# A change to a kernel

A Trainium2 kernel in Tile. Each change is traced through the code before it is run; then its result is given, and at the end why.

## The inputs

From the reference program:

~~~python
D_MODEL = 2048
BATCH = 1
SEQ = 256
DEPTH = 2
GRID_W = 64
CTX_LEN = 256
HEAD_DIM = 128
N_Q_HEADS = 8
N_KV_HEADS = 2
Q_PER_KV = N_Q_HEADS // N_KV_HEADS
ATTN_W = N_Q_HEADS * HEAD_DIM
KV_W = N_KV_HEADS * HEAD_DIM
Q_BLOCK = 128
ATTN_SCALE = HEAD_DIM ** -0.5
ROPE_THETA = 10000.0
AXIS_DIM = HEAD_DIM // 2
N_FREQ = AXIS_DIM // 2
CONV_CH = 1024
CONV_WIDTH = 31
CHUNK = 128
SGU_W = D_MODEL
SGU_GROUPS = 8
SGU_GW = SGU_W // SGU_GROUPS
EV_SPLITS = [KV_W, 2 * KV_W, 2 * KV_W + ATTN_W, 2 * KV_W + 2 * ATTN_W,
             2 * KV_W + 2 * ATTN_W + 2 * CONV_CH]
EV_IN = 2 * KV_W + 2 * ATTN_W + 3 * CONV_CH
EV_MIX = ATTN_W + CONV_CH
OD_IN = 3 * SGU_W
N_EVEN = (DEPTH + 1) // 2
N_ODD = DEPTH // 2
EPS = 1e-6
kernel_name = "hybrid_gqa_conformer_sgu_prefix_block"
_first_inputs = setup_inputs
_narrow_inputs = setup_inputs
~~~

The reference program's inputs, by name, type and shape:

~~~text
x: float32 [1, 256, 2048]
c: float32 [1, 2048]
ctx: float32 [1, 256, 2048]
c_ctx: float32 [2048]
ada_w: float32 [2, 2048, 6144]
ada_b: float32 [2, 6144]
norm_g: float32 [2, 2048]
ev_w_in: float32 [1, 2048, 5632]
ev_q_norm: float32 [1, 128]
ev_k_norm: float32 [1, 128]
ev_dw_w: float32 [1, 31, 1024]
ev_dw_b: float32 [1, 1024]
ev_ln_g: float32 [1, 1024]
ev_ln_b: float32 [1, 1024]
ev_w_out: float32 [1, 2048, 2048]
od_w_in: float32 [1, 2048, 6144]
od_ln_g: float32 [1, 2048]
od_ln_b: float32 [1, 2048]
od_ws: float32 [1, 8, 128, 128]
od_bs: float32 [1, 8, 128]
od_w_out: float32 [1, 2048, 2048]
final_g: float32 [2048]
~~~

## The kernel

This version passes the check below. Parts that the changes do not touch are left out, as marked.

~~~python
import math
from contextlib import ExitStack, nullcontext
import numpy as np
import concourse.bass as bass
import concourse.tile as tile
from concourse import mybir
from concourse.masks import make_identity
from concourse._compat import with_exitstack
F32 = mybir.dt.float32
F32R = mybir.dt.float32r
AF = mybir.ActivationFunctionType
ALU = mybir.AluOpType
AX = mybir.AxisListType
D = 2048
NKB = 16
T = 256
EPS = 1e-6
HD = 128
NQ = 8
NKV = 2
CW = 31
PAD = 15
SMALL = {}
_off = 0
for _n, _w in (
    ("ada_b", 96), ("norm_g", 32), ("dw_w", 8 * CW), ("dw_b", 8), ("ln_g", 8), ("ln_b", 8),
    ("od_ln_g", 16), ("od_ln_b", 16), ("final_g", 16),
):
    SMALL[_n] = (_off, _w)
    _off += _w
SMALL_W = _off
BANKS = {"acc": "a", "S": "s", "conv": "m", "ada": "m", "cbp": "c"}
BUFS = {'a': 3, 's': 1, 'm': 3, 'c': 1}
ZG = ()
S0 = 3
TL = (1, 0, 2, 2)
L0 = 2
CR = 2
L1 = 2
P2 = 4
NF = 3
HTB = 3
MH = 0
MP = 8
RT = 2
NB = 13
PB = 6
AD = 3
WP = 1
PSC = 1
KVB = 4
ORD = 0
MXP = 0
NL = 80
RW = 10
RS = 4
LA = 12
SA = 4
P0 = 30
P1 = 134
PACE = 1.4
PACEA = 1.25
GROUPS = ((0, 2), (2, 2), (4, 4), (8, 4), (12, 4))
G = len(GROUPS)
KVG = ((), (0,), (1,), (2,), (3,))
KVL = 0
BG = (1,)
G1 = 0
EX = (3, 1, 18, 4, 14, 18)
XTRA = (0, 0, 0, 6, 0)
TSET = ((0, 4096), (0, 5120), (1, 0), (1, 2048), (1, 1024), (1, 3072), (1, 4096), (1, 5120))
NBLK = [(0, kind * D + k0 * 128, n * 128) for k0, n in GROUPS for kind in range(2)]
NOFF, _n = {}, 0
for _l, _c, _w in NBLK:
    NOFF[_l, _c] = _n
    _n += D * _w // (128 * 1024)
@with_exitstack
def backbone_kernel(
    ctx: ExitStack,
    tc: tile.TileContext,
    xT_d: bass.AP,
    cT_d: bass.AP,
    rows_d: bass.AP,
    cs_d: bass.AP,
    ccol_d: bass.AP,
# ... lines 86 to 98 left out
):
    nc = tc.nc
    con = ctx.enter_context(tc.tile_pool(name="con", bufs=1))
    ring = ctx.enter_context(tc.tile_pool(name="ring", bufs=3))
    big = ctx.enter_context(tc.tile_pool(name="big", bufs=NB))
    tmp = ctx.enter_context(tc.tile_pool(name="tmp", bufs=2))
    psum = ctx.enter_context(tc.tile_pool(name="psum", bufs=8, space=bass.MemoryType.PSUM))
    cnt = [0]
    def ld(dst, src):
        i = nc.sync.dma_start(dst, src)
        cnt[0] += 1
        return tc.keep_in_program_order(i) if cnt[0] <= NL else i
    def bank(name):
        tag = BANKS.get(name, "m")
        return psum.tile([128, 512], F32, tag=tag, name=name, bufs=BUFS[tag])
    def s8(name, shape=(8, T), dt=F32):
        return big.tile([128] + list(shape), dt, tag="s8", name=name)
    xh = [s8(f"xT{i}") for i in range(2)]
    ld(xh[0], xT_d[:, 0:8, :])
    ccol = tmp.tile([128, NKB, 32], F32, tag="P", name="ccol", bufs=PB)
    nc.gpsimd.memset(ccol, 0.0)
    cin = con.tile([128, NKB, 2], F32, name="cin")
    ld(cin, ccol_d)
    nc.scalar.activation(ccol[:, :, 0:2], cin, AF.Silu)
    crow = tmp.tile([4, 512], F32, tag="sg", name="crow", bufs=3)
    ld(crow, crow_d)
    nc.scalar.activation(crow, crow, AF.Silu)
    rows = con.tile([10, 128], F32, name="rows")
    ld(rows, rows_d)
    ld(xh[1], xT_d[:, 8:16, :])
    small = con.tile([128, SMALL_W], F32, name="small")
    ld(small, small_d)
    def sm(n, i=0, w=None):
        o, tot = SMALL[n]
        return small[:, o + i : o + i + (tot if w is None else w)]
    ident = con.tile([128, 128], F32, name="ident")
    make_identity(nc, ident)
    onesD = con.tile([128, 32], F32, name="onesD")
    nc.vector.memset(onesD, 1.0 / D)
    onesC = con.tile([128, 32], F32, name="onesC")
    nc.vector.memset(onesC, 1.0 / 1024)
    ones1 = con.tile([128, 128], F32, name="ones1")
    nc.vector.memset(ones1, 1.0)
    epsc = con.tile([128, 1], F32, name="epsc")
    nc.vector.memset(epsc, EPS)
    rowh = con.tile([10, 128], F32R, name="rowh")
    rowl = con.tile([10, 128], F32R, name="rowl")
    nc.vector.tensor_copy(rowh, rows)
    nc.vector.tensor_tensor(out=rowl, in0=rows, in1=rowh.bitcast(F32), op=ALU.subtract)
    sel = con.tile([10, 10], F32R, name="sel")
    nc.vector.tensor_copy(sel, ident[0:10, 0:10])
    def bcast(dst, n, hi=rowh, lo=rowl, k=10):
        nc.tensor.matmul(dst, sel[0:k, n : n + 1].broadcast_to([k, 128]), hi, start=True, stop=False)
        nc.tensor.matmul(dst, sel[0:k, n : n + 1].broadcast_to([k, 128]), lo, start=False, stop=True)
    cb = s8("cb", (2048,))
    crh = tmp.tile([4, 512], F32R, tag="sg", name="crh", bufs=3)
    crl = tmp.tile([4, 512], F32R, tag="sg", name="crl", bufs=3)
    nc.vector.tensor_copy(crh, crow)
    nc.vector.tensor_tensor(out=crl, in0=crow, in1=crh.bitcast(F32), op=ALU.subtract)
    for q in range(4):
        pb = bank("cb_p")
        bcast(pb, q, crh, crl, 4)
        nc.scalar.copy(cb[:, q * 512 : (q + 1) * 512], pb)
    q4 = con.tile([128, 128], F32, name="q4")
    nc.vector.memset(q4, 0.0)
    for g in range(4):
        nc.vector.memset(q4[32 * g : 32 * g + 1, :], 1.0)
    def colsum(p, ones, src, n, tot):
        g = n % 4
        nc.tensor.matmul(p[32 * g : 32 * g + 32, :T], ones, src, start=n < 4, stop=n >= tot - 4, tile_position=(0, 32 * g))
    def colsum_all(p):
        r = tmp.tile([128, T], F32, tag="adar", name="csum", bufs=1)
        nc.scalar.copy(r, p[:, :T])
        o = bank("csum_p")
        nc.tensor.matmul(o[:, :T], q4, r, start=True, stop=True)
        return o
    def colsum_rstd(p):
        r = tmp.tile([128, T], F32, tag="adar", name="csum", bufs=1)
        nc.scalar.copy(r, p[:, :T])
        o = bank("csum_p")
        for c in range(2):
            nc.tensor.matmul(o[:, c : c + 1], r[:, c * 128 : c * 128 + 128], q4[:, 0:1], start=True, stop=True)
        rs = tmp.tile([128, 2], F32, tag="rs", name="rs", bufs=2)
        rsqrt(rs, o[:, 0:2])
        o = bank("csum_b")
        for c in range(2):
            nc.tensor.matmul(o[:, c * 128 : c * 128 + 128], rs[:, c : c + 1].broadcast_to([128, 128]), ident,
                             start=True, stop=True)
        return o[:, :T]
    wrm = con.tile([128, 1], F32, name="wrm")
    def warm(func):
        tc.keep_in_program_order(nc.scalar.activation(wrm, epsc, func))
    def rsqrt(dst, src):
        nc.scalar.activation(dst, src, AF.Sqrt, bias=epsc)
        nc.vector.reciprocal(dst, dst)
    def xb(kb):
        return xh[kb // 8][:, kb % 8, :]
    crit = {}
    def after(key):
        return tc.issue_after(crit[key]) if key in crit else nullcontext()
    modv = [con.tile([128, 3, NKB], F32, name=f"modv{i}") for i in range(2)]
    modc = con.tile([128, 2, NKB], F32, name="modc")
    class Job:
        raw = None
        pool = False
    def adat_pair(l, ca, cb_):
        ja, jb = adat_jobs(l, ca), adat_jobs(l, cb_)
        return [j for u in range(4) for js in (ja, jb) for j in js[4 * u : 4 * u + 4]]
    cbq = {"q": None}
    def cb_part(q):
        if cbq["q"] != q:
            cbq["q"], cbq["t"] = q, bank("cbp")
            nc.vector.tensor_copy(cbq["t"], cb[:, q * 512 : (q + 1) * 512])
    def adat_jobs(l, c0):
        js = []
        n = TSET.index((l, c0))
        res = tmp.tile([128, 8, 4], F32, tag="adat", name="adat", bufs=2)
        order = range(4) if n // 2 % 2 == 0 else range(3, -1, -1)
        for u, q in enumerate(order):
            for t in range(4):
                jb = Job()
                jb.kind = "A"
                def load(jb=jb, t=t, q=q):
                    jb.raw = ring.tile([128, 2, 512], F32, tag="raw", name="traw", bufs=RW)
                    ld(jb.raw, adat_d[n, q, t].rearrange("p (a b) -> p a b", a=2))
# ... lines 224 to 241 left out
    def adan_jobs(l, c0, cw, slot=1):
        js = []
        nk = slot * 1024 // cw
        w = max(128, cw // 4)
        nq = cw // w
        st8 = {}
        for u in range(NKB // nk):
            jb = Job()
            jb.kind = "A"
            def load(jb=jb, u=u):
                if slot == 2:
                    jb.raw = s8("braw", (nk, cw))
                else:
                    jb.raw = ring.tile([128, nk, cw], F32, tag="raw", name="araw", bufs=RW)
                n0 = NOFF[l, c0] + u * slot
                ld(jb.raw.rearrange("p a c -> p (a c)").rearrange("p (s x) -> p s x", s=slot),
                   ada_d[n0 : n0 + slot].rearrange("s p x -> p s x"))
            def mm(jb=jb, u=u):
                if u == 0:
                    st8["p"] = bank("ada")
                for a in range(nk):
                    kb = u * nk + a
                    for q in range(nq):
                        g = q + nq * (kb % (4 // nq))
                        nc.tensor.matmul(st8["p"][32 * g : 32 * g + 32, :w], ccol[:, kb, :],
                                         jb.raw[:, a, q * w : (q + 1) * w], start=kb < 4 // nq, stop=kb >= NKB - 4 // nq,
                                         tile_position=(0, 32 * g))
                if u == NKB // nk - 1:
                    ada_fin(l, c0, cw, st8["p"])
            jb.load, jb.split, jb.mm = load, lambda: None, mm
            js.append(jb)
        return js
    def ada_fin(l, c0, cw, p):
        w = max(128, cw // 4)
        nq, nb = cw // w, w // 128
        r = tmp.tile([128, 256], F32, tag="adar", name="adar", bufs=1)
        nc.scalar.copy(r[:, :w], p[:, :w])
        pt = bank("adat")
# ... lines 280 to 292 left out
    def w_job(src, width, mmf, tot=1024):
        jb = Job()
        jb.kind = "W"
        def load():
            jb.raw = ring.tile([128, tot], F32, tag="raw", name="raw", bufs=RW)
            ld(jb.raw, src)
        def split():
            jb.hi = ring.tile([128, tot // width, width], F32R, tag="whi", name="whi", bufs=RS)
            jb.lo = ring.tile([128, tot // width, width], F32R, tag="wlo", name="wlo", bufs=RS)
            hv = jb.hi.rearrange("p a b -> p (a b)")
            with after("critA"):
                nc.scalar.activation(hv, jb.raw, AF.Copy)
            eng = nc.gpsimd if jb.pool else nc.vector
            with after("crit"):
                eng.tensor_tensor(out=jb.lo.rearrange("p a b -> p (a b)"), in0=jb.raw, in1=hv.bitcast(F32),
                                  op=ALU.subtract)
        jb.load, jb.split, jb.mm = load, split, lambda: mmf(jb)
        return jb
    def w_rows(jobs, src, kbs, h, post):
        accs = {}
        parts = [(kq, [kb % 4 for kb in kbs if kb // 4 == kq]) for kq in sorted({kb // 4 for kb in kbs})]
        for n, (kq, kts) in enumerate(parts):
            def mmf(jb, kq=kq, n=n, kts=kts):
                if n == 0:
                    accs["t"] = bank("acc")
                a = accs["t"]
                for kt in kts:
# ... lines 320 to 329 left out
                if n == len(parts) - 1:
                    post(a)
            jobs.append(w_job(src[kq][:, kts[0] * 256 : (kts[-1] + 1) * 256], 256, mmf, len(kts) * 256))
    def w_cols(jobs, src_f, kbs, hs, post):
        parts = [(kp, [kb % 2 for kb in kbs if kb // 2 == kp]) for kp in sorted({kb // 2 for kb in kbs})]
        accs = {}
        for n, (kp, kts) in enumerate(parts):
            def mmf(jb, kp=kp, n=n, kts=kts):
                if n == 0:
                    for i in range(len(hs)):
                        accs[i] = bank("acc")
                for i, (h, ch) in enumerate(hs):
                    for k, kt in enumerate(kts):
                        hh, hl = h(kp * 2 + kt)
                        sl = slice(ch * 128, ch * 128 + 128)
                        s0 = n == 0 and k == 0
                        s1 = n == len(parts) - 1 and k == len(kts) - 1
# ... lines 347 to 349 left out
                if n == len(parts) - 1:
                    for i in range(len(hs)):
                        post(i, accs[i])
            jobs.append(w_job(src_f(kp)[:, kts[0] * 512 : (kts[-1] + 1) * 512], 512, mmf, len(kts) * 512))
    def hook(fn):
        jb = Job()
        jb.kind = "H"
        jb.load = jb.split = lambda: None
        jb.mm = fn
        return jb
    def rms_rB(src_half, name):
        pr = bank("rms")
        for i in range(2):
            sq = s8("sq")
            nc.scalar.activation(sq, src_half[i], AF.Square)
            if i == 1:
                warm(AF.Sqrt)
            for k in range(8):
                colsum(pr, onesD, sq[:, k, :], i * 8 + k, 16)
        rB = tmp.tile([128, T], F32, tag="rB", name=name, bufs=2)
        nc.scalar.copy(rB, colsum_rstd(pr))
        return rB
    def split_act(src, hi, lo):
        st["critA"] = nc.scalar.activation(hi, src, AF.Copy).ins
        return nc.vector.tensor_tensor(out=lo, in0=src, in1=hi.bitcast(F32), op=ALU.subtract)
    def make_h(src_f, rB, shift, scale, hh, hl, kbs, m=8, rP=None, mh=0):
        prev = None
        for k0 in range(kbs[0], kbs[-1] + 1, 2):
            n = min(2, kbs[-1] + 1 - k0)
            t = tmp.tile([128, 2, T], F32, tag="ht", name="ht", bufs=HTB)
            r = rP if rP is not None and k0 < kbs[0] + MP else rB
            for k in range(n):
                kb = k0 + k
                with tc.issue_after(prev.ins) if prev is not None and k0 <= kbs[0] + mh and k == 0 else nullcontext():
                    prev = nc.vector.scalar_tensor_tensor(out=t[:, k, :], in0=src_f(kb, 1)[:, 0, :], scalar=scale[:, kb : kb + 1],
                                                          in1=r, op0=ALU.mult, op1=ALU.mult)
                hi = hh[:, kb % m, :]
                st["critA"] = nc.scalar.activation(hi, t[:, k, :], AF.Identity, bias=shift[:, kb : kb + 1]).ins
            for k in range(n):
                kb = k0 + k
                hi, lo = hh[:, kb % m, :], hl[:, kb % m, :]
                i = nc.vector.scalar_tensor_tensor(out=lo, in0=t[:, k, :], scalar=shift[:, kb : kb + 1], in1=hi.bitcast(F32),
                                                   op0=ALU.add, op1=ALU.subtract)
            if k0 <= kbs[0] + CR:
                crit["crit"], crit["critA"] = i.ins, st["critA"]
    side = {"attn": [], "conv": []}
    zT = {}
    gaT = s8("gaT")
    gbT = s8("gbT")
    h0 = {}
    at = {}
    cv = {}
    hc = {}
    st = {}
    def stats0():
        with tc.high_priority():
            st["rx"] = rms_rB(xh, "rB0")
    def load_ctx():
        st["cx"] = [s8(f"cT{i}") for i in range(2)]
        for i in range(2):
            ld(st["cx"][i], cT_d[:, i * 8 : (i + 1) * 8, :])
    def statsc():
        st["rc"] = rms_rB(st["cx"], "rBc")
    def prep_x(g):
        k0, n = GROUPS[g]
        if k0 % 4 == 0:
            st["h"] = s8("h0", (2, 4, T), F32R)
        h = st["h"]
        for kb in range(k0, k0 + n):
            h0[kb] = (h[:, 0, kb % 4, :], h[:, 1, kb % 4, :])
        make_h(lambda k, n: xh[k // 8][:, k % 8 : k % 8 + n, :], st["rx"], modv[0][:, 0], modv[0][:, 1], h[:, 0],
               h[:, 1], range(k0, k0 + n), 4)
    def prep_c(kq):
        h = s8("hc", (2, 4, T), F32R)
        for kb in range(kq * 4, kq * 4 + 4):
            hc[kb] = (h[:, 0, kb % 4, :], h[:, 1, kb % 4, :])
        make_h(lambda k, n: st["cx"][k // 8][:, k % 8 : k % 8 + n, :], st["rc"], modc[:, 0], modc[:, 1], h[:, 0], h[:, 1],
               range(kq * 4, kq * 4 + 4), 4)
    def hx(kb):
        return h0[kb]
    def hcx(kb):
        return hc[kb]
    def weave(a, b):
        out, n = [], 0
        for i, x in enumerate(a):
            out.append(x)
            want = (i + 1) * len(b) // len(a) // WP * WP
            out.extend(b[n:want])
            n = want
        return out + b[n:]
    def ada_group(g):
        k0, n = GROUPS[g]
        slot = 2 if g in BG else 1
        return weave(adan_jobs(0, k0 * 128, n * 128, slot), adan_jobs(0, D + k0 * 128, n * 128, slot))
    def part(dst, a, g):
        if g == 0:
            nc.scalar.copy(dst, a)
        else:
            nc.vector.tensor_tensor(out=dst, in0=a, in1=dst, op=ALU.add)
    turns = []
    def two_steps(first, second):
        side["attn"].append(first)
        if turns:
            side["attn"].append(turns.pop(0))
        turns.append(second)
    def kv_part(kqs):
        js = [hook(lambda kq=kq: prep_c(kq)) for kq in kqs]
        last = kqs[-1] == 3
        for cg in range(2):
            accs = {}
            for kq in kqs:
                def mmf(jb, cg=cg, kq=kq, accs=accs):
                    for i, h in enumerate((hx, hcx)):
                        if kq == kqs[0]:
                            accs[i] = bank("acc")
                        for k in range(4):
                            hh, hl = h(kq * 4 + k)
                            for c in range(2):
                                o = accs[i][:, c * 256 : (c + 1) * 256]
                                sl = slice(c * 128, c * 128 + 128)
                                end = kq == kqs[-1] and k == 3
                                nc.tensor.matmul(o, hh[:, sl], jb.hi[:, k, :], start=kq == kqs[0] and k == 0 and c == 0,
                                                 stop=False, skip_group_check=True)
                                nc.tensor.matmul(o, hh[:, sl], jb.lo[:, k, :], start=False, stop=False,
                                                 skip_group_check=True)
                                nc.tensor.matmul(o, hl[:, sl], jb.hi[:, k, :], start=False, stop=end,
                                                 skip_group_check=True)
                        if kq == kqs[-1]:
                            if "kv" not in at:
                                at["kv"] = s8("kv_sb", (4, 512))
                            part(at["kv"][:, 2 * i : 2 * i + 2, cg * 256 : (cg + 1) * 256],
                                 accs[i].rearrange("p (a b) -> p a b", a=2), kqs[0])
                            if cg == 0 and last:
                                for c in (2 * i, 2 * i + 1):
                                    two_steps(lambda c=c: rope_k(c), lambda c=c: turn_k(c))
                js.append(w_job(w_kv[cg, kq], 256, mmf))
        return js
    def q_part():
        js = []
        for cg in range(2):
            def post(i, a, cg=cg):
                if "q" not in at:
                    at["q"] = s8("q_sb", (2, 1024))
                nc.scalar.copy(at["q"][:, i, cg * 512 : (cg + 1) * 512], a)
                two_steps(lambda: rope_q(i, cg), lambda: turn_q(i, cg))
            w_cols(js, lambda kp, cg=cg: w_q[cg, kp], range(16), [(hx, 0), (hx, 1)], post)
        return js
    def z_part(which, g=None):
        js = []
        kbs = range(16) if g is None else range(GROUPS[g][0], sum(GROUPS[g]))
        for i in range(4):
            cg = (0 if which == 0 else 12) + i
            def post(a, i=i):
                if which not in zT:
                    zT[which] = s8(f"z{which}T")
                d = zT[which][:, 2 * i : 2 * i + 2, :].rearrange("p a b -> p (a b)")
                if g is None:
                    nc.scalar.activation(d, a, AF.Silu)
                else:
                    part(d, a, g)
                    if g == G - 1:
                        nc.scalar.activation(d, d, AF.Silu)
            w_rows(js, w_gate[cg], kbs, hx, post)
        return js
    TAPS = [PAD] + [t for t in range(CW) if t != PAD]
    def conv_taps(i, t0, t1):
        if i % 2 == 0 and t0 == 0:
            cv[f"p{i // 2}"] = bank("conv")
        p = cv[f"p{i // 2}"]
        for n in range(t0, t1):
            t = TAPS[n]
            w = sm("dw_w", i * CW + t, 1)
            a, b = max(0, PAD - t), min(T, T + PAD - t)
            o = p[:, (i % 2) * T + a : (i % 2) * T + b]
            y = cv["g"][:, i, a + t - PAD : b + t - PAD]
            if n == 0:
                nc.vector.tensor_scalar(out=o, in0=y, scalar1=w, scalar2=sm("dw_b", i, 1), op0=ALU.mult, op1=ALU.add)
            else:
                nc.vector.scalar_tensor_tensor(out=o, in0=y, scalar=w, in1=o, op0=ALU.mult, op1=ALU.add)
        if i % 2 == 1 and t1 == CW:
            cv["y"] = cv["g"]
            nc.scalar.copy(cv["y"][:, i - 1 : i + 1, :].rearrange("p a b -> p (a b)"), p)
    def conv_stats():
        pm = bank("cmean")
        for b in range(8):
            colsum(pm, onesC, cv["y"][:, b, :], b, 8)
        pm = colsum_all(pm)
        pv = bank("cvar")
        for p in range(4):
            y = cv["y"][:, 2 * p : 2 * p + 2, :]
            nc.vector.tensor_tensor(out=y, in0=y, in1=pm[:, :T].unsqueeze(1).broadcast_to([128, 2, T]),
                                    op=ALU.subtract)
            sq = tmp.tile([128, 2, T], F32, tag="sg", name="csq", bufs=3)
            nc.scalar.activation(sq, y, AF.Square)
            for b in range(2):
                colsum(pv, onesC, sq[:, b, :], 2 * p + b, 8)
        warm(AF.Sqrt)
        cv["r"] = tmp.tile([128, T], F32, tag="rB", name="rBv", bufs=2)
        nc.scalar.copy(cv["r"], colsum_rstd(pv))
        warm(AF.Silu)
        cv["h"] = (s8("mBh", dt=F32R), s8("mBl", dt=F32R))
    def conv_fin(p):
        s = slice(p * 2, p * 2 + 2)
        y = cv["y"][:, s, :]
        nc.vector.tensor_tensor(out=y, in0=y, in1=cv["r"].unsqueeze(1).broadcast_to([128, 2, T]), op=ALU.mult)
        for i in range(p * 2, p * 2 + 2):
            nc.scalar.activation(cv["y"][:, i, :], cv["y"][:, i, :], AF.Silu, bias=sm("ln_b", i, 1),
                                 scale=sm("ln_g", i, 1))
        nc.vector.tensor_tensor(out=y, in0=y, in1=zT[1][:, s, :], op=ALU.mult)
        split_act(y, cv["h"][0][:, s, :], cv["h"][1][:, s, :])
    def glu_part(g):
        js = []
        last = g == G - 1
        kbs = range(GROUPS[g][0], sum(GROUPS[g]))
        for i in range(4):
            da = gaT[:, 2 * i : 2 * i + 2, :].rearrange("p a b -> p (a b)")
            db = gbT[:, 2 * i : 2 * i + 2, :].rearrange("p a b -> p (a b)")
            def post_a(a, i=i, da=da):
                part(da, a, g)
            def post_b(a, i=i, da=da, db=db):
                part(db, a, g)
                if last:
                    cv["g"] = gaT
                    nc.scalar.activation(db, db, AF.Sigmoid)
                    nc.vector.tensor_tensor(out=da, in0=da, in1=db, op=ALU.mult)
                    for b in (2 * i, 2 * i + 1):
                        for t0 in range(0, CW, 4):
                            side["conv"].append(lambda b=b, t0=t0: conv_taps(b, t0, min(CW, t0 + 4)))
            w_rows(js, w_gate[4 + i], kbs, hx, post_a)
            w_rows(js, w_gate[8 + i], kbs, hx, post_b)
        return js
    knb = con.tile([128, 128], F32, name="knb")
    rtab = {}
    def rope_tables():
        cs = tmp.tile([128, 2, 128], F32, tag="sg", name="cs", bufs=3)
        ld(cs, cs_d)
        qnb = tmp.tile([128, 128], F32, tag="sqj", name="qnb", bufs=1)
        for n, dst in enumerate((qnb, knb)):
            pb = bank("qnb_p")
            bcast(pb[:, :128], n)
            nc.scalar.copy(dst, pb[:, :128])
        for nm, g in (("q", qnb), ("k", knb)):
            tt = tmp.tile([128, 2, 4, 64], F32, tag="P", name=f"rt_{nm}", bufs=PB)
            rtab[nm] = tt
            for c in range(2):
                co, si = (cs[:, n, c * 64 : c * 64 + 64] for n in range(2))
                for n, (gg, t) in enumerate(((0, co), (1, si), (0, si), (1, co))):
                    nc.vector.tensor_tensor(out=tt[:, c, n, :], in0=g[:, gg * 64 : gg * 64 + 64], in1=t, op=ALU.mult)
    def rope(dst, src, nm, c, nh):
        def tb(n):
            return rtab[nm][:, c, n : n + 1, :].broadcast_to([128, nh, 64])
        e, o = src[:, :, 0:64], src[:, :, 64:128]
        t1 = tmp.tile([128, nh, 64], F32, tag="rp1", name="rp1", bufs=1)
        t2 = tmp.tile([128, nh, 64], F32, tag="rp2", name="rp2", bufs=1)
        nc.gpsimd.tensor_tensor(out=t1, in0=e, in1=tb(0), op=ALU.mult)
        nc.gpsimd.tensor_tensor(out=t2, in0=o, in1=tb(1), op=ALU.mult)
        nc.gpsimd.tensor_tensor(out=dst[:, :, 0:64], in0=t1, in1=t2, op=ALU.subtract)
        nc.gpsimd.tensor_tensor(out=t1, in0=e, in1=tb(2), op=ALU.mult)
        nc.gpsimd.tensor_tensor(out=t2, in0=o, in1=tb(3), op=ALU.mult)
        nc.gpsimd.tensor_tensor(out=dst[:, :, 64:128], in0=t1, in1=t2, op=ALU.add)
    def head_rstd(src, n, name, mul=None):
        ssq = tmp.tile([128, n], F32, tag=name, name=name, bufs=4)
        for h in range(n):
            junk = tmp.tile([128, 128], F32, tag="sqj", name="sqj", bufs=1)
            nc.scalar.activation(junk, src[:, h * 128 : (h + 1) * 128], AF.Square, scale=HD ** -0.5,
                                 accum_out=ssq[:, h : h + 1])
        rsqrt(ssq, ssq)
        if mul is not None:
            nc.vector.tensor_scalar(out=ssq, in0=ssq, scalar1=mul, scalar2=None, op0=ALU.mult)
        return ssq
    def rope_k(i):
        if "kT" not in at:
            at["kT"] = con.tile([128, NKV, 512], F32, name="kT")
        src = at["kv"][:, i, 0:256]
        r = head_rstd(src, 2, "kss")
        kr = tmp.tile([128, 2, 128], F32, tag="kr", name="kr", bufs=2)
        for h in range(2):
            nc.scalar.activation(at["kv"][:, i, h * 128 : (h + 1) * 128], at["kv"][:, i, h * 128 : (h + 1) * 128],
                                 AF.Copy, scale=r[:, h : h + 1])
        s3 = src.rearrange("p (h d) -> p h d", h=2)
        if i < 2:
            rope(kr, s3, "k", i, 2)
        else:
            nc.gpsimd.tensor_tensor(out=kr, in0=s3, in1=knb.unsqueeze(1).broadcast_to([128, 2, 128]), op=ALU.mult)
        at["kr", i] = kr
    def turn_k(i):
        kr = at.pop(("kr", i))
        pt = bank("ktp")
        for h in range(2):
            nc.tensor.transpose(pt[:, h * 128 : (h + 1) * 128], kr[:, h, :], ident)
        nc.scalar.copy(at["kT"][:, :, i * 128 : (i + 1) * 128], pt[:, :256].rearrange("p (h k) -> p h k", h=2))
    def rope_q(i, cg):
        if "qT" not in at:
            at["qT"] = s8("qT", (NQ, T))
            at["rq"] = {}
        src = at["q"][:, i, cg * 512 : (cg + 1) * 512]
        at["rq"][i, cg] = head_rstd(src, 4, "qss", HD ** -0.5)
        qr = tmp.tile([128, 4, 128], F32, tag="P", name="qr", bufs=PB)
        rope(qr, src.rearrange("p (h d) -> p h d", h=4), "q", i, 4)
        at["qr", i, cg] = qr
    def turn_q(i, cg):
        qr = at.pop(("qr", i, cg))
        pt = bank("qtp")
        for h in range(4):
            nc.tensor.transpose(pt[:, h * 128 : (h + 1) * 128], qr[:, h, :], ident)
        nc.scalar.copy(at["qT"][:, cg * 4 : cg * 4 + 4, i * 128 : (i + 1) * 128],
                       pt.rearrange("p (h k) -> p h k", h=4))
    def attn_head(kvh, c, hq):
        h = kvh * 4 + hq
        S = bank("S")
        nc.tensor.matmul(S, at["qT"][:, h, c * 128 : (c + 1) * 128], at["kT"][:, kvh, :], start=True, stop=True)
        mx = tmp.tile([128, 4], F32, tag="mx", name="mx", bufs=4)
        rq = at["rq"][c, kvh][:, hq : hq + 1]
        nc.vector.tensor_reduce(out=mx[:, 0:1], in_=S, axis=AX.X, op=ALU.max)
        nc.vector.tensor_scalar(out=mx[:, 1:2], in0=mx[:, 0:1], scalar1=rq, scalar2=-1.0, op0=ALU.mult, op1=ALU.mult)
        P = tmp.tile([128, 512], F32, tag="P", name="P", bufs=PB)
        nc.scalar.activation(P, S, AF.Exp, bias=mx[:, 1:2], scale=rq, accum_out=mx[:, 2:3])
        nc.vector.reciprocal(mx[:, 3:4], mx[:, 2:3])
        if PSC:
            nc.scalar.activation(P, P, AF.Copy, scale=mx[:, 3:4])
        else:
            nc.vector.tensor_scalar(out=P, in0=P, scalar1=mx[:, 3:4], scalar2=None, op0=ALU.mult)
        at["P", kvh, c, hq] = P
    def attn_tr(kvh, c, hq):
        if hq == 0:
            at["PT"] = s8("PT", (4, 4, 128))
        P = at.pop(("P", kvh, c, hq))
        pt = bank("ptp")
        for kc in range(4):
            nc.tensor.transpose(pt[:, kc * 128 : (kc + 1) * 128], P[:, kc * 128 : (kc + 1) * 128], ident)
        nc.scalar.copy(at["PT"][:, :, hq, :], pt.rearrange("p (c q) -> p c q", c=4))
    def attn_pv(kvh, c):
        if "mix" not in at:
            at["mix"] = s8("mixA")
        o = bank("O")
        for kc in range(4):
            nc.tensor.matmul(o, at["kv"][:, kc, 256 + kvh * 128 : 384 + kvh * 128],
                             at["PT"][:, kc, :, :].rearrange("p h q -> p (h q)"), start=kc == 0, stop=kc == 3)
        s = slice(kvh * 4, kvh * 4 + 4)
        t = slice(c * 128, c * 128 + 128)
        nc.scalar.copy(at["mix"][:, s, t], o.rearrange("p (h q) -> p h q", h=4))
    def attn_fin():
        at["h"] = (s8("mAh", dt=F32R), s8("mAl", dt=F32R))
        for p in range(2):
            s = slice(p * 4, p * 4 + 4)
            (nc.gpsimd if MXP else nc.vector).tensor_tensor(out=at["mix"][:, s, :], in0=at["mix"][:, s, :], in1=zT[0][:, s, :], op=ALU.mult)
            split_act(at["mix"][:, s, :], at["h"][0][:, s, :], at["h"][1][:, s, :])
    def attn_steps():
        out = []
        todo = [(kvh, c, hq) for kvh in range(NKV) for c in range(2) for hq in range(4)]
        for n in range(len(todo) + AD):
            if n < len(todo):
                out.append(lambda n=n: attn_head(*todo[n]))
            if n >= AD:
                out.append(lambda n=n: attn_tr(*todo[n - AD]))
                if (n - AD) % 4 == 3:
                    out.append(lambda n=n: attn_pv(*todo[n - AD][:2]))
        out.append(("za", attn_fin))
        return out
    def hm(kb):
        a, b = (at if kb < 8 else cv)["h"]
        return a[:, kb % 8, :], b[:, kb % 8, :]
    def out_part(w, l, h, fin, kbs, last):
        segs = []
        for cg in range(8):
            js = []
            def post(a, cg=cg):
                for b in range(2):
                    kb = 2 * cg + b
                    nc.vector.scalar_tensor_tensor(out=xb(kb), in0=a[:, b * T : (b + 1) * T],
                                                   scalar=modv[l][:, 2, kb : kb + 1], in1=xb(kb), op0=ALU.mult,
                                                   op1=ALU.add)
                if last:
                    fin(cg)
            w_rows(js, w[cg], kbs, h, post)
            segs += js
        return segs
    l1 = {}
    def rms_acc(key):
        def fin(cg):
            if cg == 0:
                l1[key] = bank("rms1")
            sq = tmp.tile([128, 2, T], F32, tag="sg", name="sq2", bufs=3)
            s = slice((2 * cg) % 8, (2 * cg) % 8 + 2)
            nc.scalar.activation(sq, xh[cg // 4][:, s, :], AF.Square)
            if key == "r2" and cg < 7:
                for kb in (2 * cg, 2 * cg + 1):
                    nc.scalar.activation(xb(kb), xb(kb), AF.Copy, scale=sm("final_g", kb, 1))
            if cg == 6:
                warm(AF.Sqrt)
# ... lines 740 to 742 left out
    def prep1(g):
        rP = None
        if g == 0:
            rP = colsum_rstd(l1["r1"])
            l1["rB"] = tmp.tile([128, T], F32, tag="rB", name="rB1", bufs=2)
            l1["h"] = {}
            if MP < 8:
                nc.scalar.copy(l1["rB"], rP)
        l1["h"][g] = (s8("h1h", dt=F32R), s8("h1l", dt=F32R))
        make_h(lambda k, n: xh[k // 8][:, k % 8 : k % 8 + n, :], l1["rB"], modv[1][:, 0], modv[1][:, 1], *l1["h"][g],
               range(g * 8, g * 8 + 8), rP=rP, mh=MH if g == 0 else 0)
        if g == 0 and MP >= 8:
            nc.scalar.copy(l1["rB"], rP)
    def h1(kb):
        a, b = l1["h"][kb // 8]
        return a[:, kb % 8, :], b[:, kb % 8, :]
    def v_part(g):
        js = []
        for cg in range(4):
            def post(i, a, cg=cg):
                if g == 0:
                    if cg == 0:
                        l1[f"v{i}"] = s8(f"v{i}", (2048,))
                        l1[f"st{i}"] = con.tile([128, 4, 6], F32, name=f"bst{i}")
                    nc.scalar.copy(l1[f"v{i}"][:, cg * 512 : (cg + 1) * 512], a)
                    return
                vs = l1[f"v{i}"][:, cg * 512 : (cg + 1) * 512]
                nc.vector.tensor_tensor(out=vs, in0=a, in1=vs, op=ALU.add)
                nc.scalar.activation(vs, vs, AF.Gelu_apprx_tanh)
                nc.vector.bn_stats(l1[f"st{i}"][:, cg, :], vs)
                if cg == 3:
                    mv = con.tile([128, 4], F32, name=f"mv{i}")
                    nc.vector.bn_aggr(mv[:, 0:2], l1[f"st{i}"])
                    rsqrt(mv[:, 2:3], mv[:, 1:2])
                    nc.vector.tensor_scalar(out=mv[:, 3:4], in0=mv[:, 0:1], scalar1=mv[:, 2:3], scalar2=-1.0,
                                            op0=ALU.mult, op1=ALU.mult)
                    v = l1[f"v{i}"]
                    nc.scalar.activation(v, v, AF.Identity, bias=mv[:, 3:4], scale=mv[:, 2:3])
            w_cols(js, lambda kp, cg=cg: w_v[cg, kp], range(g * 8, g * 8 + 8), [(h1, 0), (h1, 1)], post)
        return js
    def sgu_const():
        wsT = s8("wsT", (8, 128))
        ld(wsT, wsT_d)
        l1["wsT"] = wsT
        brs = s8("brs", (2, 8, 128))
        bsB, rsB = brs[:, 0], brs[:, 1]
        for j in range(2):
            pb = bank("bs_p")
            for g in range(4):
                bcast(pb[:, g * 128 : (g + 1) * 128], 2 + j * 4 + g)
            nc.scalar.copy(bsB[:, j * 4 : j * 4 + 4, :].rearrange("p a b -> p (a b)"), pb)
            pr = bank("rsum")
            nc.tensor.matmul(pr, ones1, wsT[:, j * 4 : j * 4 + 4, :].rearrange("p a b -> p (a b)"), start=True,
                             stop=True)
            nc.scalar.copy(rsB[:, j * 4 : j * 4 + 4, :].rearrange("p a b -> p (a b)"), pr)
        l1["bsB"], l1["rsB"] = bsB, rsB
    def sgu(i):
        pm = bank("sgu")
        for b in range(2):
            blk = 2 * i + b
# ... lines 803 to 805 left out
        mx = tmp.tile([128, 2, T], F32, tag="sg", name="mixed", bufs=3)
        for b in range(2):
            blk = 2 * i + b
            bt = tmp.tile([128, 1, 128], F32, tag="bt", name="bt")
            nc.vector.scalar_tensor_tensor(out=bt, in0=l1["rsB"][:, i : i + 1, :], scalar=sm("od_ln_b", blk, 1),
                                           in1=l1["bsB"][:, i : i + 1, :], op0=ALU.mult, op1=ALU.add)
            nc.vector.scalar_tensor_tensor(
                out=mx[:, b, :].rearrange("p (c t) -> p c t", c=2),
                in0=pm[:, b * T : (b + 1) * T].rearrange("p (c t) -> p c t", c=2), scalar=sm("od_ln_g", blk, 1),
                in1=bt.broadcast_to([128, 2, 128]), op0=ALU.mult, op1=ALU.add)
        m = l1[f"m{i // 4}"][:, (2 * i) % 8 : (2 * i) % 8 + 2, :]
        nc.vector.tensor_tensor(out=m, in0=m, in1=mx, op=ALU.mult)
    def u_part(g):
        js = []
        for i in range(8):
            def post(a, i=i):
                if g == 0 and i % 4 == 0:
                    l1[f"m{i // 4}"] = s8(f"m{i // 4}")
                m = l1[f"m{i // 4}"][:, (2 * i) % 8 : (2 * i) % 8 + 2, :].rearrange("p a b -> p (a b)")
                part(m, a, g)
                if g == 1:
                    nc.scalar.activation(m, m, AF.Gelu_apprx_tanh)
                    sgu(i)
            w_rows(js, w_uz[i], range(g * 8, g * 8 + 8), h1, post)
        return js
    def z1_part():
        js = []
        for i in range(8):
            def post(a, i=i):
                if i % 4 == 0:
                    l1[f"mh{i // 4}"] = (s8("m1h", dt=F32R), s8("m1l", dt=F32R))
                zb = tmp.tile([128, 2, T], F32, tag="sg", name="zb", bufs=3)
                nc.scalar.activation(zb.rearrange("p a b -> p (a b)"), a, AF.Silu)
                s = slice((2 * i) % 8, (2 * i) % 8 + 2)
                m = l1[f"m{i // 4}"][:, s, :]
                nc.vector.tensor_tensor(out=m, in0=m, in1=zb, op=ALU.mult)
                hi, lo = l1[f"mh{i // 4}"]
                split_act(m, hi[:, s, :], lo[:, s, :])
            w_rows(js, w_uz[8 + i], range(16), h1, post)
        return js
    def hm1(kb):
        a, b = l1[f"mh{kb // 8}"]
        return a[:, kb % 8, :], b[:, kb % 8, :]
    def final():
        rB = colsum_rstd(l1["r2"])
        for k in range(0, 16, 2):
            o = xh[k // 8][:, k % 8 : k % 8 + 2, :]
            if k < 14:
                nc.vector.tensor_tensor(out=o, in0=o, in1=rB.unsqueeze(1).broadcast_to([128, 2, T]), op=ALU.mult)
            else:
                for b in range(2):
                    nc.vector.scalar_tensor_tensor(out=o[:, b, :], in0=o[:, b, :], scalar=sm("final_g", k + b, 1),
                                                   in1=rB, op0=ALU.mult, op1=ALU.mult)
            nc.sync.dma_start(out_d[:, k : k + 2, :], o)
    def need(key):
        jb = hook(lambda: drain(key))
        jb.key = key
        return jb
    def drain(key, n=None):
        k = 0
        while side[key] and (n is None or k < n):
            s = side[key].pop(0)
            (s[1] if isinstance(s, tuple) else s)()
            k += 1
# ... lines 870 to 952 left out
def _rows4(w):
    k, c = w.shape
    return np.ascontiguousarray(
        w.reshape(k // 512, 4, 128, c // 256, 256).transpose(3, 0, 2, 1, 4).reshape(c // 256, k // 512, 128, 1024))
def _rows2(w):
    k, c = w.shape
    return np.ascontiguousarray(
        w.reshape(k // 256, 2, 128, c // 512, 512).transpose(3, 0, 2, 1, 4).reshape(c // 512, k // 256, 128, 1024))
def _cols(v):
    return np.ascontiguousarray(v.reshape(-1, 128).T)
# ... lines 963 to 975 left out
    def tok(x):
        return x.reshape(2, 128, 64).transpose(1, 0, 2).reshape(128, 128)
# ... lines 978 to 986 left out
    def xt(x):
        return np.ascontiguousarray(x.T.reshape(NKB, 128, T).transpose(1, 0, 2))
# ... lines 989 to 1004 left out
def kernel(**inputs):
# ... lines 1006 to 1009 left out
    args = [nc.dram_tensor(n, v.shape, mybir.dt.from_np(v.dtype), kind="ExternalInput").ap()
            for n, v in arrays.items()]
    args.append(nc.dram_tensor("out_0_dram", (128, NKB, T), F32, kind="ExternalOutput").ap())
# ... lines 1013 to 1018 left out
~~~

## The check

Each version is built for the chip and then run in the instruction-level simulator with its race detector on. The run must end, and the outputs must be finite and agree with the reference within bounds. A version can fail by a data race, a semaphore race, a deadlock, NaN or inf, wrong values, a read of memory that it has not written, or a refusal by the build. The simulator fills memory that was never written with NaN and refuses most reads of bytes that still belong to an earlier tile. Tile gives a tile its slot at its first write; tiles of one tag take their slots in the order in which the code first writes them, while other ready work may be reordered; a deadlock over slots is found when the kernel is built.

## Change 1, to the kernel above

~~~diff
--- before.py
+++ after.py
@@ -50,7 +50,6 @@
 PSC = 1
 KVB = 4
 ORD = 0
-MXP = 0
 NL = 80
 RW = 10
 RS = 4
@@ -441,11 +440,11 @@
         k0, n = GROUPS[g]
         slot = 2 if g in BG else 1
         return weave(adan_jobs(0, k0 * 128, n * 128, slot), adan_jobs(0, D + k0 * 128, n * 128, slot))
-    def part(dst, a, g):
+    def part(dst, a, g, prev=None):
         if g == 0:
             nc.scalar.copy(dst, a)
         else:
-            nc.vector.tensor_tensor(out=dst, in0=a, in1=dst, op=ALU.add)
+            nc.vector.tensor_tensor(out=dst, in0=a, in1=dst if prev is None else prev, op=ALU.add)
     turns = []
     def two_steps(first, second):
         side["attn"].append(first)
@@ -544,17 +543,16 @@
             for b in range(2):
                 colsum(pv, onesC, sq[:, b, :], 2 * p + b, 8)
         warm(AF.Sqrt)
-        cv["r"] = tmp.tile([128, T], F32, tag="rB", name="rBv", bufs=2)
-        nc.scalar.copy(cv["r"], colsum_rstd(pv))
+        cv["r"] = colsum_rstd(pv)
         warm(AF.Silu)
         cv["h"] = (s8("mBh", dt=F32R), s8("mBl", dt=F32R))
     def conv_fin(p):
         s = slice(p * 2, p * 2 + 2)
-        y = cv["y"][:, s, :]
-        nc.vector.tensor_tensor(out=y, in0=y, in1=cv["r"].unsqueeze(1).broadcast_to([128, 2, T]), op=ALU.mult)
-        for i in range(p * 2, p * 2 + 2):
-            nc.scalar.activation(cv["y"][:, i, :], cv["y"][:, i, :], AF.Silu, bias=sm("ln_b", i, 1),
-                                 scale=sm("ln_g", i, 1))
+        y = bank("cfin").rearrange("p (a b) -> p a b", a=2)
+        nc.vector.tensor_tensor(out=y, in0=cv["y"][:, s, :], in1=cv["r"].unsqueeze(1).broadcast_to([128, 2, T]), op=ALU.mult)
+        for b in range(2):
+            i = p * 2 + b
+            nc.scalar.activation(y[:, b, :], y[:, b, :], AF.Silu, bias=sm("ln_b", i, 1), scale=sm("ln_g", i, 1))
         nc.vector.tensor_tensor(out=y, in0=y, in1=zT[1][:, s, :], op=ALU.mult)
         split_act(y, cv["h"][0][:, s, :], cv["h"][1][:, s, :])
     def glu_part(g):
@@ -567,11 +565,11 @@
             def post_a(a, i=i, da=da):
                 part(da, a, g)
             def post_b(a, i=i, da=da, db=db):
-                part(db, a, g)
+                part(a if last else db, a, g, db)
                 if last:
                     cv["g"] = gaT
-                    nc.scalar.activation(db, db, AF.Sigmoid)
-                    nc.vector.tensor_tensor(out=da, in0=da, in1=db, op=ALU.mult)
+                    nc.scalar.activation(a, a, AF.Sigmoid)
+                    nc.vector.tensor_tensor(out=da, in0=a, in1=da, op=ALU.mult)
                     for b in (2 * i, 2 * i + 1):
                         for t0 in range(0, CW, 4):
                             side["conv"].append(lambda b=b, t0=t0: conv_taps(b, t0, min(CW, t0 + 4)))
@@ -672,30 +670,27 @@
         at["P", kvh, c, hq] = P
     def attn_tr(kvh, c, hq):
         if hq == 0:
-            at["PT"] = s8("PT", (4, 4, 128))
+            at["PT", kvh, c] = s8("PT", (4, 4, 128))
         P = at.pop(("P", kvh, c, hq))
         pt = bank("ptp")
         for kc in range(4):
             nc.tensor.transpose(pt[:, kc * 128 : (kc + 1) * 128], P[:, kc * 128 : (kc + 1) * 128], ident)
-        nc.scalar.copy(at["PT"][:, :, hq, :], pt.rearrange("p (c q) -> p c q", c=4))
+        nc.scalar.copy(at["PT", kvh, c][:, :, hq, :], pt.rearrange("p (c q) -> p c q", c=4))
     def attn_pv(kvh, c):
-        if "mix" not in at:
-            at["mix"] = s8("mixA")
+        if "h" not in at:
+            at["h"] = (s8("mAh", dt=F32R), s8("mAl", dt=F32R))
         o = bank("O")
+        PT = at.pop(("PT", kvh, c))
         for kc in range(4):
             nc.tensor.matmul(o, at["kv"][:, kc, 256 + kvh * 128 : 384 + kvh * 128],
-                             at["PT"][:, kc, :, :].rearrange("p h q -> p (h q)"), start=kc == 0, stop=kc == 3)
+                             PT[:, kc, :, :].rearrange("p h q -> p (h q)"), start=kc == 0, stop=kc == 3)
         s = slice(kvh * 4, kvh * 4 + 4)
         t = slice(c * 128, c * 128 + 128)
-        nc.scalar.copy(at["mix"][:, s, t], o.rearrange("p (h q) -> p h q", h=4))
-    def attn_fin():
-        at["h"] = (s8("mAh", dt=F32R), s8("mAl", dt=F32R))
-        for p in range(2):
-            s = slice(p * 4, p * 4 + 4)
-            (nc.gpsimd if MXP else nc.vector).tensor_tensor(out=at["mix"][:, s, :], in0=at["mix"][:, s, :], in1=zT[0][:, s, :], op=ALU.mult)
-            split_act(at["mix"][:, s, :], at["h"][0][:, s, :], at["h"][1][:, s, :])
+        o = o.rearrange("p (h q) -> p h q", h=4)
+        nc.vector.tensor_tensor(out=o, in0=o, in1=zT[0][:, s, t], op=ALU.mult)
+        split_act(o, at["h"][0][:, s, t], at["h"][1][:, s, t])
     def attn_steps():
-        out = []
+        out, pv = [], []
         todo = [(kvh, c, hq) for kvh in range(NKV) for c in range(2) for hq in range(4)]
         for n in range(len(todo) + AD):
             if n < len(todo):
@@ -703,9 +698,9 @@
             if n >= AD:
                 out.append(lambda n=n: attn_tr(*todo[n - AD]))
                 if (n - AD) % 4 == 3:
-                    out.append(lambda n=n: attn_pv(*todo[n - AD][:2]))
-        out.append(("za", attn_fin))
-        return out
+                    out += pv
+                    pv = [("za", lambda n=n: attn_pv(*todo[n - AD][:2]))]
+        return out + pv
     def hm(kb):
         a, b = (at if kb < 8 else cv)["h"]
         return a[:, kb % 8, :], b[:, kb % 8, :]
~~~

### Trace

1. The diff, hunk by hunk.
   - `MXP` goes.
   - `part` gains `prev`, a separate second addend.
   - `conv_stats` keeps `cv["r"]` as the PSUM slice that `colsum_rstd` returns (name `csum_b`, tag "m", 3 slots) instead of an SBUF copy in tag "rB".
   - `conv_fin` computes in a new bank `cfin` (tag "m") instead of in `cv["y"]`.
   - `glu_part` on the last group adds, applies Sigmoid and multiplies from the accumulator bank `a` (tag "a", 3 slots) instead of `db`.
   - `attn_tr`/`attn_pv` key `PT` by (kvh, c). `mixA` goes, `attn_fin` goes, and `at["h"]` is created in the first `attn_pv`, which now also multiplies by `zT[0]` and splits.
   - `attn_steps` delays each pv by one group and tags it "za".

2. Name `MXP`. The only printed reader was `attn_fin`, removed in the same diff. `at["mix"]` likewise had readers only in `attn_pv` and `attn_fin`. Lines 870 to 952 are left out, so a use there cannot be excluded, but none is printed.

3. `part(a if last else db, a, g, db)`. With `G` = 5, g = 0 gives `nc.scalar.copy(db, a)`. For g = 1 the call is `part(db, a, 1, db)`: out=db, in0=a, in1=db, the same as before. For g = 4, `last` holds: out=a, in0=a (PSUM), in1=db (SBUF). There is one PSUM input, and the fp32 output to PSUM is a 4-byte write, which the Trainium skill allows VectorE. `nc.scalar.activation(a, a, AF.Sigmoid)` is PSUM to PSUM in fp32, legal for ScalarE. Then `out=da, in0=a, in1=da` has one PSUM input. Is `da` complete by then? `post_a` for the same i is queued first by `w_rows(js, w_gate[4 + i], kbs, hx, post_a)`, so its add precedes in code. Shapes: `a` is [128,512], and `db` is 2 × 256 = 512 columns. The bank is held for three more instructions, none of which needs a later "acc" tile. Sound.

4. Does anything still read `gbT` as the sigmoid? `conv_taps` reads `cv["g"]` = `gaT`; no printed line reads `gbT` later. The values in `gaT` are a-sum times sigmoid(b-sum), as before.

5. `cv["r"]` in PSUM. `colsum_rstd` ends with two matmuls into columns 0–127 and 128–255, both start=True. The second clears bits only, not data, and nothing accumulates. `return o[:, :T]` gives an AP; `.unsqueeze(1).broadcast_to([128, 2, T])` was already used on `pm[:, :T]`, also PSUM. In `conv_fin`, in0=`cv["y"]` (SBUF) and in1=`cv["r"]` (PSUM): one PSUM input. Output y is `cfin`, in another bank, both fp32.

6. `conv_fin` for p = 0: i = 0, 1 with `y[:, 0, :]`, `y[:, 1, :]`; for p = 3: i = 6, 7. `sm("ln_b", i, 1)` and `sm("ln_g", i, 1)` keep the right index. The Silu pair works PSUM to PSUM. The product has in0=y (PSUM), in1=`zT[1]` (SBUF). `split_act(y, ...)`: ScalarE copies to `hi` in SBUF, then VectorE takes y (PSUM) and hi (SBUF). Every element of `cfin` read was written by the first multiply: 2 × 256 = 512 columns. VectorE and ScalarE alternate on one bank; each depends on the one before, and Tile orders two engines on one bank.

7. Can tag "m" deadlock, with one slot pinned from `conv_stats` to `conv_fin(3)`? Inside `conv_stats`, `csum_b` is written after `cvar` and `csum_p`. `cvar` is last read by the copy into `csum`, and `csum_p` by the Sqrt, so neither depends on a later "m" tile. At the end only `csum_b` is pinned, leaving two. `cfin` 0 to 3 are each released after their split. Interleaved users `ptp`, `O` and `ktp` hold one slot each. The conv tap banks are read before `cmean`. No cycle shows.

8. "rB" tag: `rBv` leaves; `rB0`, `rBc`, `rB1` remain with two slots, so less pressure.

9. `attn_steps` by hand, with `AD` = 3 and 16 heads. n runs 0 to 18.
   - At n = 6 (n−AD = 3): `attn_tr` of head 3, then `out += []`, and `pv` holds group 0.
   - n = 7: `attn_tr` of head 4 makes `PT` of (0,1).
   - n = 10: `attn_tr` of head 7, then pv of group 0 is appended, and group 1 becomes pending.
   - n = 14 appends pv of group 1.
   - n = 18 appends pv of group 2; `return out + pv` appends group 3.
   
   All four run once. `lambda n=n` binds n, and `todo[n - AD][:2]` gives (0,0), (0,1), (1,0), (1,1). Keys `("PT", kvh, c)` are distinct, so `at.pop` takes the right tile.

10. `attn_pv`: `o` is written by four matmuls, start on kc = 0, stop on kc = 3. `o.rearrange("p (h q) -> p h q", h=4)` is [128,4,128]; `zT[0][:, s, t]` is [128,4,128]; the hi and lo slices match. In-place multiply: one PSUM input. Coverage of `mAh`/`mAl`: kvh 0 gives heads 0–3, kvh 1 gives 4–7; c = 0, 1 gives both halves of T. Fully written before `hm` reads, provided attention is drained, as it had to be for `attn_fin`.

11. Is `zT[0]` written before pv reads it? Earlier only the last step, `("za", attn_fin)`, read it, under the "za" mark. Now all four readers carry that mark, and `drain` unwraps it by `s[1] if isinstance(s, tuple) else s`. The code that honours the mark lies in the left-out lines. The one-group delay and marking every pv are consistent with a gate on the head of the list.

12. Slots of tag "s8" (13). Live in the attention phase:
    - `xh` 2, `gaT` 1, `z0T`/`z1T` 2, `kv_sb` 1, `qT` 1: seven.
    - `PT`: formerly one, now two.
    - `mixA` one becomes `mAh`/`mAl` two.
    
    Without `cb` that is 11 against 9. With `mBh`/`mBl` it is 13, which fits exactly. With `cb` still live for late adat jobs it would be 14.

13. Does 14 become a cycle? Only if `mBh`/`mBl` are first written while two PTs wait on later attention steps. If attention is drained before `conv_fin`, then `PT`, `kv_sb`, `qT` and `z0T` are gone by then: 2+1+1+2+2 plus `cb` = 9. The order of conv against attention, and the time of the last adat job, are in left-out lines. The remaining `h0` tiles are freed by w_rows jobs, which need only "acc", "raw", "whi" and "wlo" slots, so a `PT` waiting on them does not block them. The printed lines show no cycle.

14. Weighing. Operands are legal throughout, with at most one PSUM input per VectorE instruction and fp32 PSUM writes. Values are algebraically unchanged. The riskiest new access is `zT[0][:, s, t]` in `attn_pv`, closed as far as printed by the "za" mark on each pv. The main remaining risk is a slot deadlock in "s8", which depends on an unseen order. The forecast is a pass.

Verdict before the run: it passes the check (chance of passing: 72 in 100).

### Result

The version deadlocked.

~~~text
DeadlockException: Deadlock detected!
Tile PT_4207 (needed by I-4213, InstTensorCopy from kernel.py::678) is waiting for a slot of tag 's8' of pool 'big' (bufs=13); all of that tag's slots are held by PT_3785, cb_105, gaT_136, h0_1094, h0_1637, h0_2241, h0_316, kv_sb_820, mAh_4154, mAl_4155, xT0_70, xT1_71, z0T_3510.
Tile ptp_4358 (needed by I-4359, InstMatmult from kernel.py::677) is waiting for a slot of tag 'm' of pool 'psum' (bufs=3); all of that tag's slots are held by ptp_4208, ptp_4257, ptp_4308.
Tile acc_4680 (needed by I-4681, InstMatmult from kernel.py::325) is waiting for a slot of tag 'a' of pool 'psum' (bufs=3); all of that tag's slots are held by acc_4129, acc_4333, acc_4510.
Tile whi_4711 (needed by I-4713, InstActivation from kernel.py::303) is waiting for a slot of tag 'whi' (without tag= or offset=, a tile's tag is its name) of pool 'ring' (bufs=4); all of that tag's slots are held by whi_4547, whi_4591, whi_4633, whi_4676.
Tile traw_5026 (needed by I-5027, InstDMACopy from kernel.py::107) is waiting for a slot of tag 'raw' of pool 'ring' (bufs=10); all of that tag's slots are held by raw_4504, raw_4553, raw_4631, raw_4709, raw_4747, raw_4781, raw_4822, raw_4906, raw_4949, raw_4991.
Tile cbp_5539 (needed by I-5540, InstTensorCopy from kernel.py::210) is waiting for a slot of tag 'c' of pool 'psum' (bufs=1); all of that tag's slots are held by cbp_5248.
If the tiles on a line above must be live at the same time, raise bufs= for their tag or give some of them another tag.
  line 1008, in kernel: with tile.TileContext(nc, schedule_with_timeline_sim=True) as tc:
~~~

## Trying a fix

Tag "s8": `PT_4207` waits while four `h0` tiles, `cb_105`, `gaT_136`, `kv_sb_820`, `xT0_70`, `xT1_71`, `z0T_3510`, `PT_3785`, `mAh_4154` and `mAl_4155` hold all 13 slots. The change's pv, one group late, frees `PT_3785` only after four more `attn_tr`; the first three hold the "m" slots (`ptp_4208`, `ptp_4257`, `ptp_4308`) until `PT_4207` has a slot, and `ptp_4358` waits. The `h0` tiles likely need z1 gate jobs, whose `z1T` queues behind `PT_4207`. The setting-off line creates `mAh`/`mAl` in the first `attn_pv`. A repair must keep both out until attention ends. Each `zT[0][:, s, t]` is read once, so it can take its product; the last pv then splits. The delay and the dropped `mixA` stay.

~~~diff
--- before.py
+++ after.py
@@ -678,6 +678,4 @@
         nc.scalar.copy(at["PT", kvh, c][:, :, hq, :], pt.rearrange("p (c q) -> p c q", c=4))
     def attn_pv(kvh, c):
-        if "h" not in at:
-            at["h"] = (s8("mAh", dt=F32R), s8("mAl", dt=F32R))
         o = bank("O")
         PT = at.pop(("PT", kvh, c))
@@ -688,6 +686,11 @@
         t = slice(c * 128, c * 128 + 128)
         o = o.rearrange("p (h q) -> p h q", h=4)
-        nc.vector.tensor_tensor(out=o, in0=o, in1=zT[0][:, s, t], op=ALU.mult)
-        split_act(o, at["h"][0][:, s, t], at["h"][1][:, s, t])
+        z = zT[0][:, s, t]
+        nc.vector.tensor_tensor(out=z, in0=o, in1=z, op=ALU.mult)
+        if (kvh, c) == (NKV - 1, 1):
+            at["h"] = (s8("mAh", dt=F32R), s8("mAl", dt=F32R))
+            for p in range(2):
+                s = slice(p * 4, p * 4 + 4)
+                split_act(zT[0][:, s, :], at["h"][0][:, s, :], at["h"][1][:, s, :])
     def attn_steps():
         out, pv = [], []
~~~

Ten long-lived tiles plus `qT` and two `PT` make 13. The first pv frees its `PT` for the next one; the second frees a slot for `z1T`; `qT` ends with head 15, before the fourth `PT` is needed. `mAh` and `mAl` come when the `PT` tiles are done. The multiply has one PSUM input and an exact in-place SBUF output. The remaining risk is the unseen interleaving with the convolution, where `csum_b` now holds one of three "m" slots. Chance of passing: 77 in 100.

The patched version passed the check.

The pass confirms that keeping `mAh` and `mAl` out until the last `attn_pv` breaks the cycle; it was not run on a chip. The fault is cured for the check. Given up: the product stays out of PSUM, and no split happens before the last pv. "A repair must keep both out" is too strong: the message also names more slots or another tag, but room in SBUF for more slots is not shown. The delay shares the blame, and the `z1T` link guesses at left-out job order.

## Why change 1 failed

The check's stated slot rule decides: tiles of one tag are first written in code order, so a first write that waits for a slot deadlocks when every release that could serve it depends on that write, or on one queued behind it, directly or through another tag. A release that merely comes later in the code is no deadlock, since other ready work may run first. Here `attn_pv` of group 1 takes its `O` bank in tag "m" behind four `ptp` banks, three of which wait for `PT_4207`. Before the change each `attn_pv` followed its group's fourth `attn_tr` at once and ungated, so in code order the last read of one `PT` came before the first write of the next. For its output, attention held only `mixA`; the hi and lo pair came in `attn_fin`.

On a chip. The build stops while the instructions are being ordered, so no program exists and nothing reaches a chip.

The trace in hindsight. Step 12 listed the live "s8" tiles and left out `h0`. The message shows four held, and `st["h"] = s8("h0", (2, 4, T), F32R)` with `if k0 % 4 == 0` gives exactly four. It counted `z1T`, which the message does not list, and reached 11 without `cb`.

Step 13 closed the question with "a `PT` waiting on them does not block them". That assumed the posts need no "s8" slot, yet `z_part` creates `s8(f"z{which}T")` in its post. It also tied a cycle only to `mBh`/`mBl`.

Step 7 said `ptp` holds "one slot each" and "No cycle shows". It did not ask what frees a `ptp`: `nc.scalar.copy(at["PT", kvh, c][:, :, hq, :], ...)` needs the `PT` slot first. Step 9 rightly put pv of group 1 at n = 14, after `attn_tr` of heads 8 to 11, but did not follow the slots.

The "s8" suspicion itself was right. The patched version keeps the delay and passes, so the delay deadlocked only together with the two tiles created early.

To carry over. When a change delays the last reader of a tile past the first write of the next tile in the same tag, or first writes a long-lived tile earlier, count every live tile of that tag. If the slots run out, check whether each release that could end the wait itself depends on the waiting tile, directly or through slots of another tag.
